# A change to a kernel

A Trainium2 kernel in raw Bass. Each change is traced through the code before it is run; then its result is given, and at the end why.

## The inputs

From the reference program:

~~~python
D_MODEL = 2048
BATCH = 1
SEQ = 256
DEPTH = 1
CHUNK = 64
Q_BLOCK = 128
N_BRANCH = 3
D_RNN = D_MODEL // 2
N_RNN_BLOCKS = 8
RNN_BLOCK = D_RNN // N_RNN_BLOCKS
CONV_WIDTH = 4
LRU_C = 8.0
N_HEADS = 8
HEAD_DIM = 128
D_ATTN = N_HEADS * HEAD_DIM
D_POOL = D_MODEL // 2
POOL_WINDOWS = (2, 4, 8, 16)
N_POOL_GROUPS = 4
POOL_GROUP = D_POOL // N_POOL_GROUPS
D_FF = ((-(-8 * D_MODEL // 3) + 255) // 256) * 256
NORM_EPS = 1e-6
IN_SIZES = (D_RNN, D_RNN, D_ATTN, D_ATTN, D_ATTN, N_HEADS, D_POOL, N_BRANCH * D_MODEL)
D_IN = D_RNN * 2 + D_ATTN * 3 + N_HEADS + D_POOL + N_BRANCH * D_MODEL
MIX_DIM = D_MODEL
RWKV_HEAD = 64
RWKV_DIM = MIX_DIM // 2
RWKV_HEADS = RWKV_DIM // RWKV_HEAD
RWKV_DECAY_LORA = max(32, int(round(1.8 * RWKV_DIM ** 0.5 / 32)) * 32)
RWKV_AAA_LORA = max(32, int(round(1.8 * RWKV_DIM ** 0.5 / 32)) * 32)
RWKV_MV_LORA = max(32, int(round(0.6 * RWKV_DIM ** 0.5 / 32)) * 32)
RWKV_GN_EPS = RWKV_HEAD * 1e-5
RWKV_L2_EPS = 1e-12
GDN_HEAD = 128
def setup_inputs(seed=0):
    out = dict(first_inputs(seed))
    for name, value in second_inputs(seed + 1).items():
        if name != "x":
            out[name + "_2"] = value
    return out
def setup_inputs(seed=0):
    import zlib
    import numpy as np
    out = dict(_drawn_inputs(seed))
    spreads = {}
    factors = {'b_rg': 37.67,
     'b_ig': 23.467,
     'rwkv_w_up_2': 8.0,
     'rwkv_a0_2': 3.591,
     'rwkv_k_k_2': 11.164,
     'rwkv_k_a_2': 2.701,
     'rwkv_r_k_2': 3.451,
     'rwkv_ln_w_2': 2.86,
     'rwkv_ln_b_2': 8.0,
     'gdn_norm_w_2': 3.067}
    for name, (base, spread) in spreads.items():
        noise = np.random.default_rng([zlib.crc32(name.encode()), seed]).standard_normal(out[name].shape)
        drawn = base * np.exp(spread * noise) if base else spread * noise
        out[name] = __import__('jax').numpy.asarray(drawn.astype(out[name].dtype))
    for name, factor in factors.items():
        out[name] = (out[name] * factor).astype(out[name].dtype)
    return out
~~~

## The kernel

This version passes the check below. Parts that the changes do not touch are left out, as marked.

~~~python
from contextlib import ExitStack
import concourse.bass as bass
from concourse import mybir
F32 = mybir.dt.float32
F32R = mybir.dt.float32r
ALU = mybir.AluOpType
ACT = mybir.ActivationFunctionType
AX_X = mybir.AxisListType.X
P = 128
T = 256
D = 2048
KT = D // P
NT = 8
H = 8
FF = 5632
FT = FF // P
CK = 4
CN = 512
KB = 1024
INV_LEVELS = (5, 5, 6)
NEG = -1.0e30
EPS1, EPS2 = 1e-6, 1e-5
class Gemm:
    ring, hi = 4, 2
    def __init__(self, before, strips, bodies, sources):
        self.strips, self.bodies, self.sources = strips, bodies, sources
        ring, hi = self.ring, self.hi
        self.per = sum(n for n, _ in strips)
        self.base = before.base + before.per * before.bodies if before else 0
        self.sbase = before.sbase + before.ns * before.bodies if before else 0
# ... lines 31 to 34 left out
        at = 0
# ... lines 36 to 39 left out
    def chunk(self, i, j):
        return self.base + i * self.per + j
    def landed(self, i, j):
        return 16 * (self.landed0[j % self.ring] + 1 + j // self.ring) + i * (16 * (self.per // self.ring))
    def strip(self, i, s):
        return self.sbase + i * self.ns + s
# ... lines 46 to 48 left out
def build(nc, a, out):
    ctx = ExitStack()
    with ctx:
        base = -(-nc.sbuf_base // 64) * 64
        RING, XO, HHO, HLO, HO = base, base + 48 * KB, base + 64 * KB, base + 80 * KB, base + 96 * KB
        WO = base + 112 * KB
        CO = WO + 80 * KB
        used = {}
        def at(name, shape, off, dt=F32):
            return nc.alloc_sbuf_tensor_at(name, shape, dt, offset=off)
        const_at = [CO]
        def const(name, shape, dt=F32):
            n = 4
            for s in shape[1:]:
                n *= s
            t = at(name, shape, const_at[0], dt)
            const_at[0] += -(-n // 32) * 32
            assert const_at[0] <= nc.sbuf_usable_end, name
            return t
        psum = ctx.enter_context(nc.psum_tensor("psum", [P, 8, 512], F32))
        def pair(s):
# ... lines 70 to 90 stand in the diff
        rx = proj[:, 0:NT, :]
        ry = proj[:, NT:2 * NT, :]
        t1b = at("conv_u_t", [P, NT, T], HO)
        t4b = at("gelu_t", [P, NT, T], HO + 8 * KB)
# ... lines 95 to 99 left out
        Fh = at("ffn_hi", [P, FT, T], HO, F32R)
        Fl = at("ffn_lo", [P, FT, T], HO + FT * KB, F32R)
        act_gate = at("ffn_act", [P, 4, T], HO + 2 * FT * KB)
        act_up = at("ffn_act_up", [P, 4, T], HO + 2 * FT * KB + 4 * KB)
        ident = const("ident", [P, P])
        ones = const("ones", [P, P])
# ... lines 106 to 112 stand in the diff
        ones8 = const("ones_rows", [H, T])
        neg_f = const("neg_f_cumsum", [H, T])
        bfor = const("b_forget_col", [H, 1])
        wf = const("w_forget", [P, KT, H])
# ... lines 117 to 133 left out
        col, ncols, spans = {}, 0, []
# ... lines 135 to 139 left out
        def pcol(name, k=0, rows=P):
            return par1[0:rows, col[name] + k:col[name] + k + 1]
        low = [const(f"low_mask{n}", [P, P]) for n in range(7)]
# ... lines 143 to 215 left out
        step_sem = {e: sem(f"{e}_steps") for e in STEPS}
# ... lines 217 to 227 left out
        def S(name):
            if name not in sems:
                sems[name] = sem(name)
            return sems[name]
# ... lines 232 to 243 stand in the diff
        f_logits = sem("f_logits_summed")
        sp_abs, sp_exp = sem("softplus_abs"), sem("softplus_exp")
        pool_in, pool_mm = sem("pooled_ready"), sem("pool_product")
        conv_u, gates_mm, r_sig, i_sig = sem("conv_u"), sem("lru_gate_products"), sem("lru_r"), sem("lru_i")
        lru_a, lru_th, lru_sq, lru_var, lru_root = (sem(f"lru_{x}") for x in ("decay", "tanh", "decay_squared", "variance", "input_scale"))
        gelu_sq, gelu_arg, gelu_sig = sem("gelu_squared"), sem("gelu_argument"), sem("gelu_sigmoid")
        q_scaled, f_rows = sem("q_scaled"), sem("f_rows")
        v_turned, v_tok = sem("v_transposed"), sem("v_tokens_ready")
        sc_mm, sc_max, sc_exp, sc_p, sc_t, sc_pt, sc_o, sc_y = (
            sem(f"attn_{x}") for x in ("scores", "max", "exp", "probs", "transposed", "probs_t", "product", "out"))
        y_ready, merged_ready = sem("y_split"), sem("merged_split")
# ... lines 255 to 261 stand in the diff
            return w[:, CK * k:CK * k + CK, bass.ds(c, CN)]
        def h_rhs(kt):
# ... lines 264 to 278 left out
        wo1 = Gemm(mer, [(4, mixed_rhs(0))] * 2, 2,
                   lambda i: [sl(w_o, k, i * 1024 + s * CN) for s in range(2) for k in range(4)])
        w_f1 = a["w_ffn_in"][0].rearrange("(k p) n -> p k n", p=P)
        up1 = Gemm(wo1, [(4, h_rhs)] * 2, FF // CN,
                   lambda i: [sl(w_f1, k, i * CN + s * FF) for s in range(2) for k in range(4)])
        w_d1 = a["w_ffn_out"][0].rearrange("(k p) n -> p k n", p=P)
        dn1 = Gemm(up1, [(4, None)], FT // CK,
# ... lines 286 to 291 left out
        wo2 = Gemm(in2, [(4, mixed_rhs(1))] * 2, 2,
                   lambda i: [sl(w_o2, k, i * 1024 + s * CN) for s in range(2) for k in range(4)])
        w_gu2 = [a[n][0].rearrange("(k p) n -> p k n", p=P) for n in ("ffn_w_gate_2", "ffn_w_up_2")]
        up2 = Gemm(wo2, [(4, h_rhs)] * 2, FF // CN,
                   lambda i: [sl(w_gu2[s], k, i * CN) for s in range(2) for k in range(4)])
        w_d2 = a["ffn_w_down_2"][0].rearrange("(k p) n -> p k n", p=P)
        dn2 = Gemm(up2, [(4, None)], FT // CK,
                   lambda i: [w_d2[:, bass.ds(i * CK, CK), c * CN:(c + 1) * CN] for c in range(4)])
        def wait(e, s, v):
            if isinstance(v, int) and v <= 0:
                return
            e.wait_ge(s, v)
        def settler(e, name):
            n = [0]
            def settle(ins):
                n[0] += 1
                ins.then_inc(chain[name], 1)
                e.wait_ge(chain[name], n[0])
            return settle
        def loops(e, g, body, last=None):
            last = g.bodies if last is None else last
            body(0)
            if last == 2:
                body(1)
            else:
                with e.Fori(1, last) as i:
                    body(i)
# ... lines 319 to 325 stand in the diff
                for n, k in g:
                    src = a[n]
                    src = src if n in ("g_final", "final_norm_w_2") else src[0]
# ... lines 329 to 332 left out
                    elif n == "rwkv_mu_2":
                        sp.dma_start(tile[r + 26:r + 27, 0:32], src[26 * P:3360].rearrange("(r c) -> r c", r=1)).then_inc(par_landed, 16)
                        sp.dma_start(tile[r:r + 26, :], src[0:26 * P].rearrange("(r c) -> r c", c=P)).then_inc(par_landed, 16)
# ... lines 336 to 339 left out
                    sp.dma_start(tile[r:r + k, :], src).then_inc(par_landed, 16)
# ... lines 341 to 346 left out
            def load(g, i, *more):
                for j, src in enumerate(g.sources(i, *more)):
                    wait(sp, chunks_used, g.chunk(i, j) - g.ring + 1)
                    sp.dma_start(raw[j % g.ring][:], src).then_inc(landed[j % g.ring], 16)
            def loads(g, last=None):
                loops(sp, g, lambda i: load(g, i), last)
            loads(in1, 5)
            load(in1, 5)
            sp.wait_ge(chunks_used, in1.end)
            sp.dma_start(w_rg[:], a["w_rg"][0].rearrange("n c d -> c n d")).then_inc(mw_landed, 16)
            sp.dma_start(w_ig[:], a["w_ig"][0].rearrange("n c d -> c n d")).then_inc(mw_landed, 16)
            sp.dma_start(w_pl[:], a["w_pool"][0].rearrange("g (t p) d -> p g t d", p=P)).then_inc(mw_landed, 16)
            sp.wait_ge(pool_mm, 4)
            sp.wait_ge(gates_mm, 8)
            for j, src in enumerate(mer.sources(0)):
                if j == 2:
                    sp.wait_ge(sc_mm, H)
                if j >= mer.ring:
                    sp.wait_ge(chunks_used, mer.chunk(0, j) - mer.ring + 1)
                sp.dma_start(raw[j % mer.ring][:], src).then_inc(landed[j % mer.ring], 16)
# ... lines 367 to 374 stand in the diff
            with sp.Fori(1, 3) as i:
                load(in2, i)
            with sp.Fori(3, 6) as i:
                load(in2, i, N_RWKV - 3072)
            sp.wait_ge(chunks_used, in2.end)
            sp.dma_start(w_upa[0:64, :], a["rwkv_w_up_2"][0]).then_inc(S("ups_landed"), 16)
            sp.dma_start(w_upa[64:P, :], a["rwkv_a_up_2"][0]).then_inc(S("ups_landed"), 16)
            sp.dma_start(w_gu[:, 0, :], a["rwkv_g_up_2"][0, 0:P]).then_inc(S("ups_landed"), 16)
            sp.dma_start(w_gu[0:32, 1, :], a["rwkv_g_up_2"][0, P:160]).then_inc(S("ups_landed"), 16)
# ... lines 384 to 393 stand in the diff
            settle = settler(gp, "gpsimd")
            gp.memset(rows[1][:], 0.0).then_inc(step("rows_cleared"), 1)
            gp.memset(ident[:], 0.0)
# ... lines 397 to 402 left out
            gp.wait_ge(chunks_used, in1.end)
# ... lines 404 to 437 left out
            gp.affine_select(out=neg_ui[:], in_=neg_ui[:], compare_op=ALU.is_ge, fill=NEG, base=0,
                             pattern=[[1, P]], channel_multiplier=-1)
            gp.affine_select(out=selrow2[:], in_=selrow2[:], compare_op=ALU.not_equal, fill=1.0, base=0,
                             pattern=[[-1, H], [0, P]], channel_multiplier=1).then_inc(step("selrow2_built"), 1)
# ... lines 442 to 466 stand in the diff
                wh, wl = hi[j % g.hi], lo[j % g.ring]
                for f in range(4):
                    for k in range(CK):
                        xh, xl = rhs(k)
                        c = slice(f * P, (f + 1) * P)
                        mm(acc[:, f, :], wh[:, k, c], xh, start=(start and k == 0 and f % 2 == 0),
                           stop=False, skip_group_check=True)
                        mm(acc[:, f, :], wl[:, k, c], xh, start=False, stop=False, skip_group_check=True)
# ... lines 475 to 481 stand in the diff
                    if g is mer and s == 3:
                        pe.wait_ge(y_ready, 3)
# ... lines 484 to 516 stand in the diff
            last.then_inc(f_logits, 1)
            v = proj[:, 4 * NT:5 * NT, :]
# ... lines 519 to 583 left out
                if h >= 2:
                    mix(h - 2)
# ... lines 586 to 596 stand in the diff
                for k in range(KT):
                    mm(bank(b)[0:m, o:o + T], w_lora[:, k, c:c + m], U[0][:, k, :], start=(k == 0 and o == 0),
                       stop=(k == KT - 1), skip_group_check=True)
# ... lines 600 to 630 left out
            def inverse(call, lv, nt, x, xt, z):
                base = sum(4 * n for n in INV_LEVELS[:call])
# ... lines 633 to 809 left out
                last = mm(b[:, o + P:o + T], v_new[:, h, :], aqk[:, 8 + h, :], start=False, stop=True, skip_group_check=True)
            last.then_inc(step("gd_o"), 1)
# ... lines 812 to 845 stand in the diff
                for j in range(j0, j1):
                    act.wait_ge(landed[j % g.ring], g.landed(i, j))
                    wait(act, chunks_used, g.chunk(i, j) - g.hi + 1)
                    A(hi[j % g.hi][:], raw[j % g.ring][:], ACT.Copy).then_inc(hi_ready, 1)
            def split(g, i, out_of, j0=0):
                for j in range(j0, g.per):
                    chunks(g, i, j, j + 1)
                    if j == 1 and not (isinstance(i, int) and i == 0):
                        out_of(i - 1, g.ns - 1)
                    elif j > 1 and j - 2 in g.ends:
                        out_of(i, g.ends[j - 2])
            def strip_done(e, g, i, s):
                end = [j for j in g.ends if g.ends[j] == s][0]
                e.wait_ge(chunks_used, g.chunk(i, end) + 1)
            def nothing(i, s):
                pass
            def rest(g, out_of):
                split(g, 0, out_of, 4)
# ... lines 864 to 870 stand in the diff
            root(1)
            rest(in1, nothing)
            def sp_e(n, x):
                act.wait_ge(sp_abs, n + 1)
                A(x, x, ACT.Exp, scale=-1.0).then_inc(sp_exp, 1)
            sp_e(0, spt[1][:])
            sp_e(1, fT[1][:])
            for b in range(4):
                act.wait_ge(v_turned, b + 1)
                A(vtok[:, :, 2 * b * P:2 * (b + 1) * P].rearrange("p t (h c) -> p h t c", h=2),
                  bank(b).rearrange("p (h t c) -> p h t c", h=2, t=2), ACT.Copy).then_inc(v_tok, 1)
            for b0, name, dst, done in ((0, "b_rg", rx, r_sig), (4, "b_ig", t2, i_sig)):
                for n in range(NT):
                    act.wait_ge(gates_mm, b0 + n // 2 + 1)
                    A(dst[:, n, :], bank(b0 + n // 2)[:, (n % 2) * T:(n % 2 + 1) * T], ACT.Sigmoid,
                      bias=pcol(name, n)).then_inc(done, 1)
# ... lines 887 to 901 left out
            def soft(h):
# ... lines 903 to 908 left out
                A(probs[:, h % 2, P:3 * P], b[:, P:3 * P], ACT.Exp, bias=neg_max[:, z + 1:z + 2],
                  accum_out=rowsum[:, z + 1:z + 2]).then_inc(sc_exp, 1)
            def turned(h):
                act.wait_ge(sc_t, h + 1)
                if h >= 2:
                    act.wait_ge(sc_o, h - 1)
                A(probsT[:, h % 2, :], bank(6 + h % 2)[:, 0:3 * P], ACT.Copy).then_inc(sc_pt, 1)
# ... lines 916 to 920 left out
            def gate(i, s):
# ... lines 922 to 924 left out
                elif s % 6 == 5:
# ... lines 926 to 930 left out
                    A(Mh[:, m, :], merged[:, m, :], ACT.Copy).then_inc(merged_hi, 1)
# ... lines 932 to 934 left out
            A(yh[1][:], t2[:], ACT.Copy).then_inc(y_hi, 1)
            A(yh[2][:], t4[:], ACT.Copy).then_inc(y_hi, 1)
            split(mer, 0, gate, 2)
            split(mer, 1, gate)
            chunks(wo1, 0, 0, 2)
# ... lines 940 to 946 stand in the diff
                def f(i, s):
                    k = n * g.bodies
                    if s == 0:
                        act.wait_ge(strips_out, g.strip(i, 0) + 1)
                        wait(act, ffn_split, k + i)
                        A(act_up[:], act_gate[:], ACT.Sigmoid).then_inc(ffn_sig, 1)
                    else:
                        act.wait_ge(ffn_up, k + i + 1)
                        A(Fh[:, bass.ds(4 * i, 4), :], act_up[:], ACT.Copy).then_inc(ffn_hi, 1)
                return f
            def out_ffn(wo, up, dn, n_norm, n, rhs):
# ... lines 958 to 969 left out
                with act.Fori(1, dn.bodies - 1) as i:
                    chunks(dn, i, 0, 4)
            n_root_of = {1: 2, 3: 5}
# ... lines 973 to 984 stand in the diff
                split(in2, i, nothing)
            for i, h, part in ((4, 0, "qk"), (5, 1, "v")):
# ... lines 987 to 1062 left out
            A(w_g[:].rearrange("p k n -> p (k n)"), psum[:, 4:6, :].rearrange("p b n -> p (b n)"), ACT.Copy).then_inc(step("gd_w_out"), 1)
            act.wait_ge(*at_step("gd_s"))
            A(s_g[:].rearrange("p k n -> p (k n)"), psum[:, 6:8, :].rearrange("p b n -> p (b n)"), ACT.Copy).then_inc(step("gd_s_out"), 1)
# ... lines 1066 to 1070 left out
            A(o_sq[:], o_g[:], ACT.Square).then_inc(step("gd_o_sq"), 1)
# ... lines 1072 to 1075 left out
            for q in range(2):
                act.wait_ge(y2_made, q + 1)
                A(Mh[:, 8 + 4 * q:12 + 4 * q, :], yfin[:, 8 + 4 * q:12 + 4 * q, :], ACT.Copy).then_inc(y2_hi, 1)
# ... lines 1079 to 1119 stand in the diff
                    r = j % g.ring
                    V.tensor_tensor(lo[r][:], raw[r][:], hi[j % g.hi][:].bitcast(F32), ALU.subtract).then_inc(lo_ready, 1)
            def rstds(rows=P, n=4):
                return rstd[0:rows, :].unsqueeze(1).to_broadcast([rows, n, T])
            def split(g, i, out_of, j0=0, later=None, last=None):
                for j in range(j0, g.per):
                    chunks(g, i, j, j + 1)
                    first = isinstance(i, int) and i == 0
                    for d, f in enumerate((out_of, later, last)):
                        if f is None:
                            continue
                        if j == d and not first:
                            f(i - 1, g.ns - 1)
                        elif j > d and j - 1 - d in g.ends:
                            f(i, g.ends[j - 1 - d])
# ... lines 1135 to 1152 left out
            def to_proj(g, dst):
                def f(i, s):
                    strip_done(dve, g, i, s)
                    V.tensor_tensor(dst[:, bass.ds(i * 8 + s * 4, 4), :], pair(s % 2), rstds(), ALU.mult).then_inc(strips_out, 1)
                return f
            def rest(g, out_of):
                split(g, 0, out_of, 4)
# ... lines 1160 to 1172 stand in the diff
            c0 = col["lru_lambda"]
            settle(V.tensor_scalar(spt[0][:], par1[:, c0:c0 + NT], -1.0, None, ALU.mult))
# ... lines 1175 to 1269 left out
            def merge(i, s):
# ... lines 1271 to 1282 left out
                if b:
                    dve.wait_ge(strips_out, mer.strip(i, s) + 1)
                    V.tensor_tensor(m, m, gated[:], ALU.add).then_inc(merged_sum, 1)
            def merge_low(i, s):
                if s % 6 == 5:
# ... lines 1288 to 1290 left out
                    V.tensor_tensor(Ml[0][:, k, :], merged[:, k, :], Mh[:, k, :].bitcast(F32), ALU.subtract).then_inc(merged_ready, 1)
# ... lines 1292 to 1296 left out
            chunks(wo1, 0, 1, 3)
            merge_low(1, 11)
# ... lines 1299 to 1308 stand in the diff
                    strip_done(dve, g, i, s)
                    k = n * g.bodies
                    if s == 0:
                        wait(dve, ffn_up, k + i)
                        V.tensor_tensor(act_gate[:], pair(0), rstds(), ALU.mult).then_inc(strips_out, 1)
                        return
                    dve.wait_ge(ffn_silu, k + i + 1)
                    V.tensor_tensor(act_up[:], pair(1), rstds(), ALU.mult).then_inc(strips_out, 1)
                    dve.wait_ge(strips_out, g.strip(i, 1) + 1)
                    V.tensor_tensor(act_up[:], act_gate[:], act_up[:], ALU.mult).then_inc(ffn_up, 1)
                def silu(i, s):
                    if s == 0:
                        dve.wait_ge(ffn_sig, n * g.bodies + i + 1)
                        V.tensor_tensor(act_gate[:], act_gate[:], act_up[:], ALU.mult).then_inc(ffn_silu, 1)
                def low(i, s):
                    if s == 1:
                        k = n * g.bodies
                        dve.wait_ge(ffn_hi, k + i + 1)
                        fh, fl = Fh[:, bass.ds(4 * i, 4), :], Fl[:, bass.ds(4 * i, 4), :]
                        V.tensor_tensor(fl, act_up[:], fh.bitcast(F32), ALU.subtract).then_inc(ffn_split, 1)
# ... lines 1329 to 1343 stand in the diff
                    split(up, i, f, 0, silu, low)
                chunks(dn, 0, 0, 1)
                f(up.bodies - 1, 1)
                chunks(dn, 0, 1, 3)
                low(up.bodies - 1, 1)
                chunks(dn, 0, 3, 4)
                with dve.Fori(1, dn.bodies - 1) as i:
# ... lines 1351 to 1376 stand in the diff
                split(in2, i, f)
            def after(i, j):
                chunks(in2, i, j, j + 1)
                if j == 0:
                    f(i - 1, 1)
                    dve.wait_ge(strips_out, in2.strip(i, 0))
# ... lines 1383 to 1396 left out
            for i, h, part in ((4, 0, "qk"), (5, 1, "v")):
# ... lines 1398 to 1417 left out
                dve.wait_ge(*at_step(f"gd_silu_{part}"))
                if i == 5:
# ... lines 1420 to 1428 stand in the diff
            V.tensor_scalar(neg_f[:], neg_f[:], dtb[:], None, ALU.add).then_inc(step("ab_out"), 1)
            V.tensor_tensor(lp[:, 0:2, :], bank(0).rearrange("p (k n) -> p k n", k=2), rstds(P, 2), ALU.mult)
            V.tensor_tensor(lp[0:32, 2, :], bank(1)[0:32, 0:T], rstd[0:32, :], ALU.mult).then_inc(step("lora_out"), 1)
# ... lines 1432 to 1440 left out
            dve.wait_ge(strips_out, in2.sbase + in2.ns * in2.bodies)
# ... lines 1442 to 1476 left out
            def inverse(call, lv, x, xt, z):
                base = sum(4 * n for n in INV_LEVELS[:call])
# ... lines 1479 to 1606 left out
            V.tensor_scalar(v4(o_r[:]), psum[:, 4:8, :], 1.0 / P, 1e-6, ALU.mult, ALU.add).then_inc(step("gd_o_mean"), 1)
# ... lines 1608 to 1614 left out
            for q in range(2):
                dve.wait_ge(y2_hi, 2 + q)
                k = slice(8 + 4 * q, 12 + 4 * q)
# ... lines 1618 to 1632 stand in the diff
          "rwkv_g_up_2", "rwkv_k_k_2", "rwkv_k_a_2", "rwkv_r_k_2", "rwkv_ln_w_2", "rwkv_ln_b_2", "gdn_conv_w_2",
          "gdn_A_log_2", "gdn_dt_bias_2", "gdn_norm_w_2", "w_out_2", "ffn_norm_w_2", "ffn_w_gate_2", "ffn_w_up_2",
          "ffn_w_down_2", "final_norm_w_2"]
# ... lines 1636 to 1648 left out
~~~

## The check

Each version is built for the chip and then run in the instruction-level simulator with its race detector on. The run must end, and the outputs must be finite and agree with the reference within bounds. A version can fail by a data race, a semaphore race, a deadlock, NaN or inf, wrong values, a read of memory that it has not written, or a refusal by the build. The simulator fills memory that was never written with NaN and refuses most reads of bytes that still belong to an earlier tile. The race detector takes semaphore waits and drains, with what follows from them, as order. Queue order serves between TensorE's matmuls and transposes, except in the row-tile case below; on another engine it does not order a compute instruction's write after an earlier compute instruction's read, whatever the distance. It also counts as data races, when nothing orders them, two engines on one PSUM bank and 32-partition quadrant, reads included; two matmuls from different row tiles of one tiling mode into one bank and quadrant; and two Pool instructions in which different Q7 cores both read or both write the same 16 partitions, the cores being counted from each operand's start partition. A wait on an engine's compute instruction covers its earlier compute instructions. Most reads of SBUF or PSUM bytes last written under another tensor's name are refused, padding included.

## Change 1, to the kernel above

~~~diff
--- before.py
+++ after.py
@@ -70,21 +70,24 @@
             return psum[:, 2 * (s % 4):2 * (s % 4) + 2, :].rearrange("p b (t n) -> p (b t) n", t=2)
         def bank(b):
             return psum[:, b, :]
+        def token_pair(s):
+            return psum[:, 2 * (s % 4):2 * (s % 4) + 2, :]
         def sem(name):
             return ctx.enter_context(nc.semaphore(name))
         raw = [at(f"weight_raw{s}", [P, CK, CN], RING + 8 * KB * s) for s in range(4)]
         lo = [at(f"weight_lo{s}", [P, CK, CN], RING + 8 * KB * s, F32R) for s in range(4)]
         hi = [at(f"weight_hi{s}", [P, CK, CN], RING + 32 * KB + 8 * KB * s, F32R) for s in range(2)]
-        X = at("residual", [P, KT, T], XO)
+        X = at("residual", [P, 2, D], XO)
         Hh = at("h_hi", [P, KT, T], HHO, F32R)
         Hl = at("h_lo", [P, KT, T], HLO, F32R)
         U = {0: at("u_in", [P, KT, T], HO), 1: at("u_ffn", [P, KT, T], WO + 32 * KB)}
-        SQ = {0: at("squares_in", [P, KT, T], WO), 1: at("squares_ffn", [P, KT, T], WO + 16 * KB)}
-        SQ2 = at("squares_gained", [P, KT, T], WO + 32 * KB)
+        squared = {0: at("squares_in", [P, 2, D], WO), 1: at("squares_ffn", [P, 2, D], WO + 16 * KB)}
+        squared2 = at("squares_gained", [P, 2, D], WO + 48 * KB)
+        XG = at("x_gained", [P, 2, D], WO + 32 * KB)
+        gain_row = at("gain_row", [P, D], WO + 72 * KB)
+        rstd_diag = at("rstd_diag", [P, 2, P], WO + 78 * KB)
         Mh = at("mixed_hi", [P, KT, T], HO, F32R)
         Ml = [at("merged_lo", [P, KT, T], WO + 48 * KB, F32R), at("y_lo2", [P, KT, T], WO, F32R)]
-        tokens = at("x_tokens", [P, 2, D], HO)
-        out_tokens = at("out_tokens", [P, 2, D], WO)
         proj = at("proj1", [P, 6 * NT, T], WO)
         TO = WO + 48 * KB
         t1, t2, t3, t4 = (at(f"temp{n}", [P, NT, T], TO + 8 * KB * n) for n in range(4))
@@ -106,7 +109,9 @@
         causal = const("causal", [P, P])
         par1 = const("par1", [P, 316])
         rstd = const("rstd", [P, T])
-        rstd_final1 = at("rstd_final1", [P, T], WO + 78 * KB)
+        ssq = const("sum_squares", [P, 2, 4])
+        ssq2 = const("sum_squares_gained", [P, 2, 4])
+        rcol, rcol1 = const("rstd_col", [P, 2]), const("rstd_col_final1", [P, 2])
         lam8 = const("lam8", [P, NT])
         spt = [const(f"sp_tmp{n}", [P, NT]) for n in range(4)]
         fT = [at(f"f_tmp{n}", [H, T], TO + KB * n) for n in range(4)]
@@ -232,12 +237,14 @@
         landed = [sem(f"chunk_landed{s}") for s in range(4)]
         hi_ready, lo_ready = sem("chunk_hi_ready"), sem("chunk_lo_ready")
         chunks_used, strips_out = sem("chunks_used"), sem("strips_evacuated")
-        x_landed, par_landed = sem("x_landed"), sem("params_landed")
+        par_landed = sem("params_landed")
         consts = sem("constants_built")
-        x_turned, par_turned, par_ready, x_ready = sem("x_transposed"), sem("params_transposed"), sem("params_ready"), sem("x_ready")
-        n_u, n_sq, n_hi, n_sum, n_mean, n_root, h_ready = (
-            sem(f"norm_{x}") for x in ("gained", "squared", "hi", "summed", "mean", "root", "split"))
-        rstd_ready, ffn_silu, ffn_up, par_gains = (sem(x) for x in ("rstd_ready", "ffn_silu", "ffn_up", "gains_ready"))
+        x_piece = [sem(f"x_landed{q}") for q in range(4)]
+        par_turned, par_ready, x_ready = sem("params_transposed"), sem("params_ready"), sem("x_ready")
+        n_turned, n_u, n_sq, n_hi, n_diag, n_sum, n_mean, n_root, h_ready = (
+            sem(f"norm_{x}") for x in ("transposed", "gained", "squared", "hi", "rstd_diag", "rstd_rows", "mean", "root", "split"))
+        gain_landed, xg_ready, final_scaled = sem("gain_row_landed"), sem("x_gained"), sem("final_scaled")
+        ffn_silu, ffn_up = sem("ffn_silu"), sem("ffn_up")
         y2_parts, y2_hi, y2_made = sem("y2_split"), sem("y2_hi"), sem("y2_made")
         merged_hi, y_hi = sem("merged_hi"), sem("y_hi")
         mw_landed, mix_tables = sem("mixer_weights_landed"), sem("mixer_tables_built")
@@ -255,7 +262,7 @@
         merged_sum, gate_sig, ffn_hi = sem("merged_added"), sem("gate_sigmoid"), sem("ffn_hi")
         pool_out, lru_iu, lam_ready = sem("pool_out"), sem("lru_gated_input"), sem("lambda_ready")
         ffn_sig, ffn_split = sem("ffn_sigmoid"), sem("ffn_split")
-        out_turned, out_copied, out_stored = sem("out_transposed"), sem("out_copied"), sem("out_stored")
+        out_stored = sem("out_stored")
         chain = {k: sem(f"{k}_order") for k in ("vector", "scalar", "gpsimd", "tensor")}
         w_in = a["w_in"][0].rearrange("(k p) n -> p k n", p=P)
         def sl(w, k, c):
@@ -319,7 +326,9 @@
         block = ctx.enter_context(nc.Block())
         @block.sync
         def _(sp):
-            sp.dma_start(tokens[:], a["x"][0].rearrange("(b p) n -> p b n", p=P)).then_inc(x_landed, 16)
+            for q in range(4):
+                sp.dma_start(X[:, :, q * CN:(q + 1) * CN],
+                             a["x"][0].rearrange("(b p) n -> p b n", p=P)[:, :, q * CN:(q + 1) * CN]).then_inc(x_piece[q], 16)
             sp.wait_ge(*at_step("rows_cleared"))
             for g, tile in zip(groups, rows):
                 r = 0
@@ -367,8 +376,12 @@
             load(mer, 1)
             loads(wo1)
             loads(up1)
-            loads(dn1)
+            loads(dn1, dn1.bodies - 1)
+            sp.wait_ge(ffn_split, FF // CN)
+            sp.dma_start(gain_row[:], a["g_final"].unsqueeze(0).to_broadcast([P, D])).then_inc(gain_landed, 16)
+            load(dn1, dn1.bodies - 1)
             sp.wait_ge(chunks_used, in2.base)
+            sp.wait_ge(n_sq, 16)
             sp.dma_start(w_lora[:], w_in2[:, :, 3072:N_RWKV]).then_inc(S("lora_w_landed"), 16)
             sp.dma_start(w_ab[:], w_in2[:, :, 6432:6448]).then_inc(S("lora_w_landed"), 16)
             load(in2, 0)
@@ -384,10 +397,13 @@
             sp.wait_ge(*at_step("gd_o"))
             loads(wo2)
             loads(up2)
-            loads(dn2)
-            sp.wait_ge(out_copied, 8)
+            loads(dn2, dn2.bodies - 1)
+            sp.wait_ge(ffn_split, 2 * (FF // CN))
+            sp.dma_start(gain_row[:], a["final_norm_w_2"].unsqueeze(0).to_broadcast([P, D])).then_inc(gain_landed, 16)
+            load(dn2, dn2.bodies - 1)
             for b in range(2):
-                sp.dma_start(out[0, b * P:(b + 1) * P, :], out_tokens[:, b, :]).then_inc(out_stored, 16)
+                sp.wait_ge(final_scaled, b + 1)
+                sp.dma_start(out[0, b * P:(b + 1) * P, :], XG[:, b, :]).then_inc(out_stored, 16)
             sp.wait_ge(out_stored, 32)
         @block.gpsimd
         def _(gp):
@@ -442,25 +458,27 @@
         @block.tensor
         def _(pe):
             mm, tr = nc.tensor.matmul, nc.tensor.transpose
+            def turn_x(q, s, x):
+                for k in range(4):
+                    for t in range(2):
+                        last = tr(pair(s)[:, k, t * P:(t + 1) * P], x[:, t, (4 * q + k) * P:(4 * q + k + 1) * P], ident[:])
+                last.then_inc(n_turned, 1)
             pe.wait_ge(consts, 2)
-            pe.wait_ge(x_landed, 16)
-            for b in range(8):
-                for k in range(2):
-                    for t in range(2):
-                        last = tr(bank(b)[:, (2 * k + t) * P:(2 * k + t + 1) * P],
-                                  tokens[:, t, (2 * b + k) * P:(2 * b + k + 1) * P], ident[:])
-                last.then_inc(x_turned, 1)
+            for q in range(3):
+                pe.wait_ge(x_piece[q], 16)
+                turn_x(q, q, X)
             pe.wait_ge(par_landed, 16 * (sum(len(g) for g in groups) + 5))
-            pe.wait_ge(x_ready, 1)
             for (c, k), tile in zip(spans, rows):
-                last = tr(bank(0)[:, c:c + k], tile[0:k, :], ident[0:k, 0:k])
+                last = tr(bank(6)[:, c:c + k], tile[0:k, :], ident[0:k, 0:k])
             last.then_inc(par_turned, 1)
-            def norm_sums(n, *squares):
-                pe.wait_ge(n_sq, 4 * n + 4)
-                for m, q in enumerate(squares):
-                    for k in range(KT):
-                        last = mm(bank(7)[:, m * T:(m + 1) * T], ones[:], q[:, k, :], start=(k == 0 and m == 0),
-                                  stop=(k == KT - 1), skip_group_check=True)
+            pe.wait_ge(par_ready, 1)
+            pe.wait_ge(x_piece[3], 16)
+            turn_x(3, 3, X)
+            def rstd_rows(n):
+                pe.wait_ge(n_diag, n + 1)
+                for t in range(2):
+                    last = mm(bank(7)[:, t * P:(t + 1) * P], ones[:], rstd_diag[:, t, :], start=(t == 0), stop=True,
+                              skip_group_check=True)
                 last.then_inc(n_sum, 1)
             def product(g, i, j, acc, rhs, start, stop):
                 pe.wait_ge(lo_ready, g.chunk(i, j) + 1)
@@ -475,7 +493,19 @@
                         last = mm(acc[:, f, :], wh[:, k, c], xl, start=False,
                                   stop=(stop and k == CK - 1), skip_group_check=True)
                 last.then_inc(chunks_used, 1)
-            def body(g, i, parts=None, n_norm=0, *squares):
+            def product_tokens(g, i, j, acc, lhs, start, stop):
+                pe.wait_ge(lo_ready, g.chunk(i, j) + 1)
+                wh, wl = hi[j % g.hi], lo[j % g.ring]
+                for t in range(2):
+                    for k in range(CK):
+                        xh, xl = lhs(k)
+                        c = slice(t * P, (t + 1) * P)
+                        mm(acc[:, t, :], xh[:, c], wh[:, k, :], start=(start and k == 0), stop=False, skip_group_check=True)
+                        mm(acc[:, t, :], xh[:, c], wl[:, k, :], start=False, stop=False, skip_group_check=True)
+                        last = mm(acc[:, t, :], xl[:, c], wh[:, k, :], start=False, stop=(stop and k == CK - 1),
+                                  skip_group_check=True)
+                last.then_inc(chunks_used, 1)
+            def body(g, i, parts=None, n_norm=0, last_turn=None):
                 j = 0
                 for s, (n, rhs) in enumerate(g.strips):
                     wait(pe, strips_out, g.strip(i, s) - 1)
@@ -484,33 +514,51 @@
                     for c in range(n):
                         if parts is not None and s == 0:
                             pe.wait_ge(parts, 4 * n_norm + c + 1)
-                            if c == 2 and squares:
-                                norm_sums(n_norm, *squares)
                         product(g, i, j, pair(s % 2), lambda k: rhs(CK * c + k), c == 0, c == n - 1)
+                        if parts is not None and s == 0 and c == 0 and last_turn:
+                            last_turn()
+                        if parts is not None and s == 0 and c == n - 1:
+                            rstd_rows(n_norm)
                         j += 1
-            def normed(g, n_norm, *squares):
-                body(g, 0, h_ready, n_norm, *squares)
+            def normed(g, n_norm, last_turn=None):
+                body(g, 0, h_ready, n_norm, last_turn)
                 with pe.Fori(1, g.bodies) as i:
                     body(g, i)
-            def down(g, i):
-                for j in range(4):
-                    def rhs(k):
-                        if isinstance(i, int):
-                            return Fh[:, CK * i + k, :], Fl[:, CK * i + k, :]
-                        return (Fh[:, bass.ds(CK * i + k, 1), :].rearrange("p a n -> p (a n)"),
-                                Fl[:, bass.ds(CK * i + k, 1), :].rearrange("p a n -> p (a n)"))
-                    if isinstance(i, int) and i == 0 and j < 2:
-                        pe.wait_ge(strips_out, g.sbase - 1 + j)
-                    product(g, i, j, pair(j), rhs, isinstance(i, int) and i == 0, isinstance(i, int) and i == g.bodies - 1)
-            def downs(g, n):
+            def out_product(g, parts, n_parts, n_norm):
+                def turned(q):
+                    pe.wait_ge(strips_out, g.sbase + q + 1)
+                    if q >= 2:
+                        pe.wait_ge(n_u, 4 * n_norm + q - 1)
+                    turn_x(q, 2 + q % 2, X)
+                for q in range(4):
+                    wait(pe, strips_out, g.sbase + q - 1)
+                    rhs = g.strips[0][1]
+                    for c in range(4):
+                        if q == 0:
+                            pe.wait_ge(parts, n_parts + c + 1)
+                        product_tokens(g, q // 2, 4 * (q % 2) + c, token_pair(q % 2), lambda k: rhs(CK * c + k), c == 0, c == 3)
+                        if q and c == 0:
+                            turned(q - 1)
+                return lambda: turned(3)
+            def downs(g, n, n_norm):
+                def lhs(i):
+                    return lambda k: (Fh[:, CK * i + k, :], Fl[:, CK * i + k, :])
                 pe.wait_ge(ffn_split, n * (FF // CN) - 1)
-                down(g, 0)
-                with pe.Fori(1, g.bodies - 1) as i:
-                    down(g, i)
-                pe.wait_ge(ffn_split, n * (FF // CN))
-                down(g, g.bodies - 1)
+                for i in range(g.bodies):
+                    if i == g.bodies - 1:
+                        pe.wait_ge(ffn_split, n * (FF // CN))
+                    for j in range(4):
+                        if i == 0 and j < 2:
+                            pe.wait_ge(strips_out, g.sbase - 1 + j)
+                        product_tokens(g, i, j, token_pair(j), lhs(i), i == 0, i == g.bodies - 1)
+                        if n_norm and i == g.bodies - 1 and j > 0:
+                            pe.wait_ge(xg_ready, j)
+                            turn_x(j - 1, j - 1, XG)
+            def last_of_down():
+                pe.wait_ge(xg_ready, 4)
+                turn_x(3, 3, XG)
             pe.wait_ge(par_ready, 1)
-            normed(in1, 0, SQ[0])
+            normed(in1, 0)
             pe.wait_ge(strips_out, in1.sbase + in1.ns * in1.bodies)
             for k in range(KT):
                 last = mm(bank(7)[0:H, 0:T], wf[:, k, :], U[0][:, k, :], start=(k == 0), stop=(k == KT - 1))
@@ -586,11 +634,10 @@
             pe.wait_ge(y_ready, 1)
             with pe.Fori(0, mer.bodies) as i:
                 body(mer, i)
-            body(wo1, 0, merged_ready, 0)
-            body(wo1, 1)
-            normed(up1, 1, SQ[1])
-            downs(dn1, 1)
-            normed(in2, 2, SQ[0], SQ2)
+            last_turn = out_product(wo1, merged_ready, 0, 1)
+            normed(up1, 1, last_turn)
+            downs(dn1, 1, 2)
+            normed(in2, 2, last_of_down)
             pe.wait_ge(strips_out, in2.sbase + in2.ns * in2.bodies)
             pe.wait_ge(S("lora_w_landed"), 32)
             for b, o, m, c in ((0, 0, P, 0), (0, T, P, P), (1, 0, 32, 2 * P)):
@@ -812,34 +859,24 @@
             pe.wait_ge(*at_step("gd_o_sq"))
             head_sums(o_sq, 4, ones).then_inc(step("gd_o_sum"), 1)
             pe.wait_ge(*at_step("gd_o_out"))
-            body(wo2, 0, y2_parts, 0)
-            body(wo2, 1)
-            normed(up2, 3, SQ[1])
-            downs(dn2, 2)
-            norm_sums(4, SQ[0])
-            pe.wait_ge(h_ready, 17)
-            for n in range(8):
-                t, b = n % 2, n // 2
-                for k in range(4):
-                    last = tr(bank(n)[:, k * P:(k + 1) * P], U[0][:, 4 * b + k, t * P:(t + 1) * P], ident[:])
-                last.then_inc(out_turned, 1)
+            last_turn = out_product(wo2, y2_parts, 0, 3)
+            normed(up2, 3, last_turn)
+            downs(dn2, 2, 0)
         @block.scalar
         def _(act):
             settle = settler(act, "scalar")
             A = nc.scalar.activation
-            def squares(n, q, sq, s, ready, sq2=None):
+            def squares(q, tmp, s, ready, x=X, sums=ssq):
                 act.wait_ge(s, ready)
-                k = slice(4 * q, 4 * q + 4)
-                last = A(sq[:, k, :], X[:, k, :], ACT.Square)
-                if sq2:
-                    for t in range(4 * q, 4 * q + 4):
-                        last = A(sq2[:, t, :], X[:, t, :], ACT.Square, scale=pcol("g_final", t))
+                c = slice(q * CN, (q + 1) * CN)
+                for t in range(2):
+                    last = A(tmp[:, t, c], x[:, t, c], ACT.Square, accum_out=sums[:, t, q:q + 1])
                 last.then_inc(n_sq, 1)
             def high(n, q, u):
                 act.wait_ge(n_u, 4 * n + q + 1)
                 k = slice(4 * q, 4 * q + 4)
                 A(Hh[:, k, :], u[:, k, :], ACT.Copy).then_inc(n_hi, 1)
-            def root(k, r=rstd):
+            def root(k, r=rcol):
                 act.wait_ge(n_mean, k)
                 A(r[:], r[:], ACT.Sqrt).then_inc(n_root, 1)
             def chunks(g, i, j0, j1):
@@ -864,7 +901,7 @@
                 with act.Fori(1, g.bodies) as i:
                     split(g, i, out_of)
             for q in range(4):
-                squares(0, q, SQ[0], x_ready, q + 1)
+                squares(q, squared[0], x_piece[q], 16)
             for q in range(4):
                 high(0, q, U[0])
             chunks(in1, 0, 0, 4)
@@ -940,7 +977,7 @@
             gate(1, 11)
             def residual_high(g, n):
                 def f(i, s):
-                    squares(n, 2 * i + s, SQ[1], strips_out, g.strip(i, s) + 1)
+                    squares(2 * i + s, squared[1], strips_out, g.strip(i, s) + 1)
                     high(n, 2 * i + s, U[1])
                 return f
             def ffn_gate(g, n):
@@ -973,12 +1010,13 @@
             out_ffn(wo1, up1, dn1, 1, 0, 2)
             chunks(dn1, dn1.bodies - 1, 0, 4)
             for q in range(4):
-                squares(2, q, SQ[0], x_ready, 5 + q, SQ2)
+                squares(q, squared[0], x_ready, 1 + q)
+                squares(q, squared2, xg_ready, 1 + q, XG, ssq2)
                 high(2, q, U[0])
                 if 0 < q < 3:
                     chunks(in2, 0, q - 1, q)
             chunks(in2, 0, 2, 4)
-            root(3, rstd_final1)
+            root(3, rcol1)
             root(4)
             split(in2, 0, nothing, 4)
             with act.Fori(1, 4) as i:
@@ -1079,41 +1117,39 @@
             out_ffn(wo2, up2, dn2, 3, 1, 2)
             chunks(dn2, dn2.bodies - 1, 0, 4)
             for q in range(4):
-                squares(4, q, SQ[0], x_ready, 9 + q)
+                squares(q, squared[0], x_ready, 5 + q)
             root(6)
-            for n in range(0, 8, 2):
-                act.wait_ge(out_turned, n + 1)
-                A(out_tokens[:, n % 2, n // 2 * 512:(n // 2 + 1) * 512], bank(n), ACT.Copy).then_inc(out_copied, 1)
         @block.vector
         def _(dve):
             settle = settler(dve, "vector")
             V = nc.vector
-            for q in range(4):
-                dve.wait_ge(x_turned, 2 * q + 2)
-                V.tensor_copy(X[:, 4 * q:4 * q + 4, :], pair(q)).then_inc(x_ready, 1)
             dve.wait_ge(par_turned, 1)
-            V.tensor_copy(par1[:], bank(0)[:, 0:ncols]).then_inc(par_ready, 1)
+            V.tensor_copy(par1[:], bank(6)[:, 0:ncols]).then_inc(par_ready, 1)
             dve.wait_ge(par_ready, 1)
-            dve.wait_ge(x_ready, 4)
-            def gained(n, q, u, gain):
-                for k in range(4 * q, 4 * q + 4):
-                    last = V.tensor_scalar(u[:, k, :], X[:, k, :], pcol(gain, k), None, ALU.mult)
+            def gained(n, q, s, u, gain):
+                dve.wait_ge(n_turned, 4 * n + q + 1)
+                for k in range(4):
+                    last = V.tensor_scalar(u[:, 4 * q + k, :], pair(s)[:, k, :], pcol(gain, 4 * q + k), None, ALU.mult)
                 last.then_inc(n_u, 1)
             def low_part(n, q, u):
                 dve.wait_ge(n_hi, 4 * n + q + 1)
                 k = slice(4 * q, 4 * q + 4)
                 V.tensor_tensor(Hl[:, k, :], u[:, k, :], Hh[:, k, :].bitcast(F32), ALU.subtract).then_inc(h_ready, 1)
-            def inverse_root(k, n, eps, r=rstd, m=0, times=None):
-                dve.wait_ge(n_sum, n)
-                b = bank(7)[:, m * T:(m + 1) * T]
+            def inverse_root(k, squared_parts, eps, r=rcol, sums=ssq, times=None):
+                dve.wait_ge(n_sq, squared_parts)
+                settle(V.reduce_sum(r[:], sums[:], AX_X))
                 if times is not None:
-                    settle(V.scalar_tensor_tensor(r[:], b, 1.0 / D, times[:], ALU.mult, ALU.mult))
                     settle(V.tensor_tensor(r[:], r[:], times[:], ALU.mult))
-                    V.tensor_scalar(r[:], r[:], eps, None, ALU.add).then_inc(n_mean, 1)
-                else:
-                    V.tensor_scalar(r[:], b, 1.0 / D, eps, ALU.mult, ALU.add).then_inc(n_mean, 1)
+                    settle(V.tensor_tensor(r[:], r[:], times[:], ALU.mult))
+                V.tensor_scalar(r[:], r[:], 1.0 / D, eps, ALU.mult, ALU.add).then_inc(n_mean, 1)
                 dve.wait_ge(n_root, k)
                 settle(V.reciprocal(r[:], r[:]))
+            def root_rows(n):
+                for t in range(2):
+                    last = V.tensor_scalar(rstd_diag[:, t, :], ident[:], rcol[:, t:t + 1], None, ALU.mult)
+                last.then_inc(n_diag, 1)
+                dve.wait_ge(n_sum, n + 1)
+                settle(V.tensor_copy(rstd[:], bank(7)[:, 0:T]))
             def chunks(g, i, j0, j1):
                 for j in range(j0, j1):
                     dve.wait_ge(hi_ready, g.chunk(i, j) + 1)
@@ -1160,13 +1196,12 @@
                 with dve.Fori(1, g.bodies) as i:
                     split(g, i, out_of)
             for q in range(4):
-                gained(0, q, U[0], "g_mix")
+                gained(0, q, q, U[0], "g_mix")
             for q in range(4):
                 low_part(0, q, U[0])
-            c0, c1 = col["attn_norm_w_2"], col["g_final"]
-            settle(V.tensor_tensor(par1[:, c0:c0 + KT], par1[:, c0:c0 + KT], par1[:, c1:c1 + KT], ALU.mult))
             chunks(in1, 0, 0, 4)
-            inverse_root(1, 1, EPS1)
+            inverse_root(1, 4, EPS1)
+            root_rows(0)
             f = to_proj(in1, proj)
             rest(in1, f)
             f(in1.bodies - 1, 1)
@@ -1299,10 +1334,9 @@
             def residual(g, n, gain):
                 def f(i, s):
                     strip_done(dve, g, i, s)
-                    r = X[:, 8 * i + 4 * s:8 * i + 4 * s + 4, :]
-                    V.tensor_tensor(r, r, pair(s), ALU.add).then_inc(strips_out, 1)
-                    dve.wait_ge(strips_out, g.strip(i, s) + 1)
-                    gained(n, 2 * i + s, U[1], gain)
+                    q = 2 * i + s
+                    r = X[:, :, q * CN:(q + 1) * CN]
+                    V.tensor_tensor(r, r, token_pair(s), ALU.add).then_inc(strips_out, 1)
                 return f
             def ffn(g, n):
                 def f(i, s):
@@ -1329,15 +1363,19 @@
                 return f, silu, low
             def out_ffn(wo, up, dn, n_norm, gain, eps, n, j0):
                 f = residual(wo, n_norm, gain)
+                gains = lambda i, s: gained(n_norm, 2 * i + s, 2 + s, U[1], gain)
                 low = lambda i, s: low_part(n_norm, 2 * i + s, U[1])
-                split(wo, 0, f, j0, None, low)
-                split(wo, 1, f, 0, None, low)
+                split(wo, 0, f, j0, gains, low)
+                split(wo, 1, f, 0, gains, low)
                 chunks(up, 0, 0, 1)
                 f(1, 1)
-                chunks(up, 0, 1, 3)
+                chunks(up, 0, 1, 2)
+                gains(1, 1)
+                chunks(up, 0, 2, 3)
                 low(1, 1)
                 chunks(up, 0, 3, 4)
-                inverse_root({1: 2, 3: 5}[n_norm], n_norm + 1, eps)
+                inverse_root({1: 2, 3: 5}[n_norm], {1: 8, 3: 20}[n_norm], eps)
+                root_rows(n_norm)
                 f, silu, low = ffn(up, n)
                 split(up, 0, f, 4, silu, low)
                 with dve.Fori(1, up.bodies) as i:
@@ -1351,26 +1389,36 @@
                     chunks(dn, i, 0, 4)
             def down_out(g, q, count):
                 dve.wait_ge(chunks_used, g.end - 3 + q)
-                r = X[:, 4 * q:4 * q + 4, :]
-                V.tensor_tensor(r, r, pair(q), ALU.add).then_inc(x_ready, 1)
+                c = slice(q * CN, (q + 1) * CN)
+                V.tensor_tensor(X[:, :, c], X[:, :, c], token_pair(q), ALU.add).then_inc(x_ready, 1)
                 dve.wait_ge(x_ready, count)
+                V.tensor_tensor(XG[:, :, c], X[:, :, c], gain_row[:, c].unsqueeze(1).to_broadcast([P, 2, CN]),
+                                ALU.mult).then_inc(xg_ready, 1)
             out_ffn(wo1, up1, dn1, 1, "g_ffn", EPS1, 0, 3)
             chunks(dn1, dn1.bodies - 1, 0, 3)
-            for q in range(4):
-                down_out(dn1, q, 5 + q)
-                gained(2, q, U[0], "attn_norm_w_2")
-                if q == 0:
-                    chunks(dn1, dn1.bodies - 1, 3, 4)
-                elif q < 3:
-                    low_part(2, q - 1, U[0])
-                    chunks(in2, 0, q - 1, q)
+            dve.wait_ge(gain_landed, 16)
+            down_out(dn1, 0, 1)
+            chunks(dn1, dn1.bodies - 1, 3, 4)
+            down_out(dn1, 1, 2)
+            gained(2, 0, 0, U[0], "attn_norm_w_2")
+            low_part(2, 0, U[0])
+            down_out(dn1, 2, 3)
+            gained(2, 1, 1, U[0], "attn_norm_w_2")
+            low_part(2, 1, U[0])
+            chunks(in2, 0, 0, 1)
+            down_out(dn1, 3, 4)
+            gained(2, 2, 2, U[0], "attn_norm_w_2")
             low_part(2, 2, U[0])
-            chunks(in2, 0, 2, 3)
+            chunks(in2, 0, 1, 2)
+            gained(2, 3, 3, U[0], "attn_norm_w_2")
             low_part(2, 3, U[0])
-            chunks(in2, 0, 3, 4)
-            inverse_root(3, 3, EPS1, rstd_final1)
-            inverse_root(4, 3, EPS2, rstd, 1, rstd_final1)
-            settle(V.tensor_tensor(rstd[:], rstd[:], rstd_final1[:], ALU.mult))
+            chunks(in2, 0, 2, 4)
+            inverse_root(3, 16, EPS1, rcol1)
+            inverse_root(4, 16, EPS2, rcol, ssq2, rcol1)
+            settle(V.tensor_tensor(rcol[:], rcol[:], rcol1[:], ALU.mult))
+            root_rows(2)
+            for t in range(2):
+                V.tensor_scalar(X[:, t, :], XG[:, t, :], rcol1[:, t:t + 1], None, ALU.mult)
             f = to_proj(in2, proj2)
             split(in2, 0, f, 4)
             with dve.Fori(1, 3) as i:
@@ -1420,9 +1468,6 @@
                     f(5, 0)
                 chunks(in2, i, 7, 8)
             f(5, 1)
-            for k in range(KT):
-                last = V.scalar_tensor_tensor(X[:, k, :], X[:, k, :], pcol("g_final", k), rstd_final1[:], ALU.mult, ALU.mult)
-            settle(last)
             dve.wait_ge(*at_step("lora_mm"))
             V.tensor_tensor(gb[:], bank(2)[0:H, T:2 * T], rstd[0:H, :], ALU.mult)
             settle(V.tensor_tensor(neg_f[:], bank(2)[0:H, 0:T], rstd[0:H, :], ALU.mult))
@@ -1618,15 +1663,12 @@
                 V.tensor_tensor(Ml[1][:, k, :], yfin[:, k, :], Mh[:, k, :].bitcast(F32), ALU.subtract).then_inc(y2_parts, 1)
             out_ffn(wo2, up2, dn2, 3, "ffn_norm_w_2", EPS2, 1, 2)
             chunks(dn2, dn2.bodies - 1, 0, 4)
+            dve.wait_ge(gain_landed, 32)
             for q in range(4):
-                down_out(dn2, q, 9 + q)
-            inverse_root(6, 5, EPS2)
-            for k in range(KT):
-                last = V.scalar_tensor_tensor(U[0][:, k, :], X[:, k, :], pcol("final_norm_w_2", k), rstd[:], ALU.mult, ALU.mult)
-            last.then_inc(h_ready, 1)
-            for n in range(1, 8, 2):
-                dve.wait_ge(out_turned, n + 1)
-                V.tensor_copy(out_tokens[:, n % 2, n // 2 * 512:(n // 2 + 1) * 512], bank(n)).then_inc(out_copied, 1)
+                down_out(dn2, q, 5 + q)
+            inverse_root(6, 24, EPS2)
+            for t in range(2):
+                V.tensor_scalar(XG[:, t, :], XG[:, t, :], rcol[:, t:t + 1], None, ALU.mult).then_inc(final_scaled, 1)
 INPUTS = ["x", "g_mix", "w_in", "b_forget", "conv_w", "conv_b", "w_rg", "b_rg", "w_ig", "b_ig", "lru_lambda", "w_pool",
           "pool_scale", "w_branch_rnn", "w_branch_attn", "w_branch_pool", "w_out", "g_ffn", "w_ffn_in", "w_ffn_out",
           "g_final", "attn_norm_w_2", "w_in_2", "rwkv_mu_2", "rwkv_w0_2", "rwkv_w_up_2", "rwkv_a0_2", "rwkv_a_up_2",
~~~

### Trace

**Step 1. Hunks in order.**
- SBUF: `X` becomes tokens-first `[P, 2, D]`. `squared`, `squared2` (WO+48..64 KB), `XG` (WO+32..48), `gain_row` (WO+72..80) and `rstd_diag` (WO+78..79) are new names; `tokens` and `out_tokens` go.
- Constants: `ssq`, `ssq2`, `rcol`, `rcol1` are added (128 bytes).
- Semaphores: `x_piece`, `n_turned`, `n_diag`, `gain_landed`, `xg_ready`, `final_scaled` come; `x_landed`, `x_turned`, `rstd_ready`, `par_gains`, `out_turned`, `out_copied` go.
- sync: x arrives in four pieces; `gain_row` loads precede the last `dn` body; a new `sp.wait_ge(n_sq, 16)` stands before the `w_lora` load; the stores wait `final_scaled`.
- tensor: `turn_x`, `rstd_rows`, `product_tokens`, `out_product` and a new `downs`; parameter rows turn in bank 6.
- scalar: `squares` uses `accum_out`; the dn1 tail calls it twice per q.
- vector: `gained` reads PSUM; `inverse_root` works on columns; `root_rows`; the dn1 tail is interleaved; X is rescaled early.

**Step 2. Start-up.** PE turns pieces 0..2 into pairs 0..2 (banks 0-5), then the parameter rows into bank 6, then piece 3 into pair 3 (banks 6-7). Is bank 6 overwritten while DVE still copies it? `pe.wait_ge(par_ready, 1)` precedes `turn_x(3, 3, X)`, which orders it. DVE's `gained(0, 3, 3, ...)` waits n_turned 4. No cycle arises, because the parameter copy precedes every `gained`.

**Step 3. Row rstd.** `ones.T @ diag(rcol)` puts `rcol[c]` in column c of every row, so the values are right. Bank 7 was read by `gained(0, 3)`. PE has waited for h_ready 4, whose DVE increments come after that read. For t=1, `start=False` meets bits cleared by t=0's start in the same bank, which by the Trainium skill's PSUM page means overwrite. Sound.

**Step 4. Overlaps.** `act_gate` begins at HO+88 KB = WO+72 and `act_up` at WO+76, so `gain_row` covers both and `rstd_diag` too. Can the gain DMA land on live data? It waits `ffn_split` 11, whose last increment follows the last read of `act_up`; PE's reading of `rstd_diag` is behind n_sum, which DVE waited for earlier. For norm 2, `rstd_diag` is written after `gain_row` is read by `down_out(dn1, 3, 4)`: xg_ready 4 goes to PE, n_turned 12 returns to DVE in `gained(2, 3, ...)`, so that write is ordered.

`XG` covers Fl tiles 4..19 (Fl starts at HO+44, XG at HO+48). These belong to bodies 1..4, finished when chunks_used reaches `g.end - 3`. Last-body tiles 40..43 lie at WO+68..72, clear of XG. Nothing collides.

**Step 5. wo1.** q=0 uses chunks 0..3 in pair 0; q=1 uses chunk 4, then `turned(0)` waits for strip 0's evacuation. DVE's `split` calls `f(0,0)` after chunk 4 and `gains` after chunk 5; PE can turn after chunk 4, so n_turned 5 arrives. `turned(2)` waits n_u 5, the reading of pair 2 by `gained(1, 0)`. Progress holds in the printed lines. The scalar side of `out_ffn` (958 to 969) is left out; its order around up1's first chunks cannot be checked.

**Step 6. n_sq counts.** `squares` increments once per call. The start gives 4, wo1 gives 4 more (8), the dn1 tail two per q (16), wo2 makes 20, dn2 24. These match `inverse_root` with 4, 8, 16, 16, 20, 24. So 16 is reached only after both `squares` calls of q=3 in the dn1 tail.

**Step 7. dn1 on PE and DVE.** In the last body PE computes j=0, j=1, waits xg_ready 1 and turns part 0. DVE's `down_out(dn1, 0, 1)` needs only chunk j=0. After j=2, xg_ready 2 comes from `down_out(dn1, 1, 2)`, after chunk 3's low part, needing only j=1. After j=3, xg_ready 3 comes from `down_out(dn1, 2, 3)`, which needs j=2 and, before it in DVE order, `low_part(2, 0)`, hence n_hi 9. Scalar gives that at q=0. All four chunks are used, so chunks_used reaches in2.base.

**Step 8. What does the new sync wait stand in front of?** The sync queue reads:
`sp.wait_ge(chunks_used, in2.base)`
`sp.wait_ge(n_sq, 16)`
then `w_lora`, `w_ab`, `load(in2, 0)`. No weight chunk of in2 is requested until n_sq is 16.

The scalar queue at the same point:
`for q in range(4):` squares, squares2, high, and
`if 0 < q < 3: chunks(in2, 0, q - 1, q)`.
- q=0: n_sq goes 8 → 10; `high(2, 0)`; no chunk.
- q=1: n_sq 10 → 12; `high(2, 1)` after `gained(2, 1)`; then `chunks(in2, 0, 0, 1)`, whose first line is `act.wait_ge(landed[j % g.ring], g.landed(i, j))`.

That wait needs in2's chunk 0 in `raw[0]`. Its only issuer is `load(in2, 0)` on sync, behind n_sq 16. Scalar holds n_sq at 12 until the chunk lands; the four remaining increments (q=2 and q=3) stand after the wait on the same queue.

**Step 9. Can anything break the circle?** Could n_sq come from elsewhere? Only `last.then_inc(n_sq, 1)` in scalar's `squares` increments it. Could `landed` be met by older loads? The formula adds `16 * (landed0 + 1 + ...)` per gemm; landed0's definition is left out, but a chunk wait that older loads met would read stale weights in the passing code too, and sync's `loads(dn1, ...)` and last `load` have put exactly dn1's chunks on the ring. Sync cannot skip ahead: its queue is one instruction stream. The old code had only the `chunks_used` wait here, which scalar could satisfy first.

Downstream, DVE stops at `chunks(in2, 0, 0, 1)` waiting for hi_ready, so xg_ready stays at 3. PE waits for lo_ready of in2's chunk 0. All four are stuck.

**Step 10. Remaining places.** The early X rescale follows n_sq 16 and xg_ready, so readers of old X are covered; algebraically `XG * rcol1` is the normed residual. In dn2, `final_scaled` increments per t and the stores wait b+1. The second gain load waits `ffn_split` 22. Nothing further disagrees.

**Step 11. Weighing.** The circle scalar (landed) → sync (n_sq 16) → scalar holds on every schedule, since both are in-order queues with fixed counts. No earlier race or illegal operand appears in the printed lines; the omitted buffer offsets and scalar lines leave small doubt. The forecast is a deadlock at the entry to in2.

Verdict before the run: it deadlocks (chance of passing: 3 in 100).

### Result

The version deadlocked.

~~~text
DeadlockException: Deadlock detected!
simulate(): machine quiescent with 57 timeline(s) still parked — deadlock:
  core 0 I-1135: parked on SemWait { wait: SyncWait { sync_type: semaphore, id: 101, ant_name: Some("tensor_steps"), wait_mode: sem_ge_imm, wait_value: Some(1), wait_reg: None }, receive_overhead_ns: 35 }
  core 0 I-12580: parked on SemWait { wait: SyncWait { sync_type: semaphore, id: 104, ant_name: Some("chunk_landed0"), wait_mode: sem_ge_imm, wait_value: Some(1088), wait_reg: None }, receive_overhead_ns: 4 }
  core 0 I-14049: parked on SemWait { wait: SyncWait { sync_type: semaphore, id: 108, ant_name: Some("chunk_hi_ready"), wait_mode: sem_ge_imm, wait_value: Some(269), wait_reg: None }, receive_overhead_ns: 7 }
[cut]
~~~

## Trying a fix

Step 8 found this circle. I-12580 parks on `chunk_landed0` at 1088 and I-14049 on `chunk_hi_ready` at 269, matching scalar and vector at in2's first chunk. Body 0 must be loaded before `sp.wait_ge(n_sq, 16)`, which should guard only `w_lora` and `w_ab`.

~~~diff
--- before.py
+++ after.py
@@ -382,8 +382,8 @@
             load(dn1, dn1.bodies - 1)
             sp.wait_ge(chunks_used, in2.base)
+            load(in2, 0)
             sp.wait_ge(n_sq, 16)
             sp.dma_start(w_lora[:], w_in2[:, :, 3072:N_RWKV]).then_inc(S("lora_w_landed"), 16)
             sp.dma_start(w_ab[:], w_in2[:, :, 6432:6448]).then_inc(S("lora_w_landed"), 16)
-            load(in2, 0)
             with sp.Fori(1, 3) as i:
                 load(in2, i)
~~~

Chunks 0 to 3 then need only `chunks_used`, so scalar can bring `n_sq` to 16. Chunks 4 to 7 wait for in2's first four products, none of which reads `w_lora`. The tensor queue asks for `lora_w_landed` only after in2, and the side loads keep both guards. No count or space changes. The remaining risk is a race or stale read past in2 that the deadlock hid, especially at left-out buffer offsets; passing is likelier than not. Chance of passing: 77 in 100.

The patched version passed the check.

The run confirms that the cycle is gone and that no race or wrong value stood behind it; the patched version was not run on a chip. The patch cures the fault. The `w_lora` and `w_ab` loads now queue behind in2's body 0. The try's "Body 0 must be loaded before" the wait is stricter than needed: scalar asks only for chunks 0 and 1 before its last `squares` calls, and the patch moves the whole body. `sp.wait_ge(chunks_used, in2.base)` still holds back in2's first chunks, as before the change, though `load` has its own waits. The printed lines show no other place to mend.

## Why change 1 failed

The rule that decides the case is from the code: a queue stops at its wait, so no increment that the wait needs may depend, directly or through other queues, on anything that the same queue issues after it, here the load of in2's chunk 0. Before the change only the wait for `in2.base` stood ahead of that load, and dn1's products, which raise `chunks_used` that far, needed nothing of in2.

A chip would likely hang too (not run): the debugging page of the Trainium skill lists unsatisfiable semaphore waits as a cause of hangs.

The trace in hindsight. The forecast was right, by the real cause: step 8 found it and step 9 closed the ways out. One aside in step 9 is false: the `chunks_used` wait as one "which scalar could satisfy first". Only the tensor queue increments `chunks_used`, in `last.then_inc(chunks_used, 1)`; scalar merely supplies dn1's high parts.

Step 8's counts 8, 10, 12 and step 4's tiles 4 to 19 hold on recount. Step 5 left scalar lines of `out_ffn` open and step 9 left `landed0` open; the stop at in2's first chunk shows that wo1 and up1 ran through and that older loads did not meet the wait. The trace named no second fault, and the pass of the patched version shows none that the check can find.

To carry over. When a wait is added ahead of a load on an in-order queue, list the increments it needs and check that none depends, directly or through other queues, on that load or on anything else behind the wait, above all where another queue interleaves the next product's first chunks with the work being counted.
